# A change to a kernel

A Trainium2 kernel in raw Bass. Each change is traced through the code before it is run; then its result is given, and at the end why.

## The inputs

From the reference program:

~~~python
D_MODEL = 1024
BATCH = 1
SEQ = 512
DEPTH = 1
CHUNK = 64
SG_BLOCK = 128
A_WIDTH = 1024
A_GROUPS = 8
A_GROUP_DIM = A_WIDTH // A_GROUPS
B_WIDTH = 1024
B_GROUPS = 8
CONV_WIDTH = 3
D_FF = 4 * D_MODEL
N_BRANCHES = 2
EPS = 1e-6
IN_COLS = 2 * A_WIDTH + 3 * B_WIDTH + N_BRANCHES * D_MODEL
Q_BLOCK = 128
SB_HEAD_DIM = 64
SB_HEADS = (D_MODEL // 2) // SB_HEAD_DIM
SB_WIDTH = SB_HEADS * SB_HEAD_DIM
GLA_HEADS = 4
GLA_DV = (D_MODEL // 2) // GLA_HEADS
GLA_DK = GLA_DV // 2
GLA_VWIDTH = GLA_HEADS * GLA_DV
GLA_KWIDTH = GLA_HEADS * GLA_DK
GLA_GATE_RANK = 16
GLA_TAU = 16.0
MIX_WIDTH = SB_WIDTH + GLA_VWIDTH
D_FF_2 = 2816
N_MOD = 6
IN_SPLITS = (SB_WIDTH, SB_WIDTH, SB_WIDTH,
             GLA_KWIDTH, GLA_KWIDTH, GLA_VWIDTH,
             GLA_VWIDTH, GLA_GATE_RANK)
IN_WIDTH = sum(IN_SPLITS)
_drawn_inputs = setup_inputs
def setup_inputs(seed=0):
    out = dict(first_inputs(seed))
    for name, value in second_inputs(seed + 1).items():
        if name != "x":
            out[name + "_2"] = value
    return out
def setup_inputs(seed=0):
    import zlib
    import numpy as np
    out = dict(_drawn_inputs(seed))
    spreads = {}
    factors = {'b_gate': 8.0,
     'g_norm1_2': 2.686,
     'g_gla_out_2': 6.492,
     'g_norm2_2': 3.897,
     'b_conv_2': 8.0,
     'g_final_2': 2.878}
    for name, (base, spread) in spreads.items():
        noise = np.random.default_rng([zlib.crc32(name.encode()), seed]).standard_normal(out[name].shape)
        drawn = base * np.exp(spread * noise) if base else spread * noise
        out[name] = __import__('jax').numpy.asarray(drawn.astype(out[name].dtype))
    for name, factor in factors.items():
        out[name] = (out[name] * factor).astype(out[name].dtype)
    return out
~~~

## The kernel

This version passes the check below. Parts that the changes do not touch are left out, as marked.

~~~python
from contextlib import ExitStack
import concourse.bass as bass
from concourse import mybir
P = 128
S = 512
D = 1024
KT = D // P
UNIT = 256
NBLK = S // P
EPS = 1e-6
F2 = 2816
SB_HEADS, SB_DIM = 8, 64
GLA_HEADS, DK, DV, CHUNK = 4, 64, 128, 64
NCH = S // CHUNK
RANK = 16
TAU = 16.0
# ... lines 17 to 21 left out
ACT = mybir.ActivationFunctionType
QUADS = [("v", 2), ("u", 2), ("ga", 2), ("pa", 2), ("cg", 2), ("xs", 2), ("bg", 2), ("gb", 2), ("pb", 2),
         ("out", 2), ("ff", 16), ("w2", 6), ("out2", 2), ("mlp", 12), ("last_up", 3), ("last_down", 2)]
FIRST = {}
# ... lines 26 to 37 stand in the diff
C_NMIX, C_BGATE, C_NV, C_CONV, C_NFF, C_C, C_NFIN = 0, 8, 24, 32, 56, 64, 72
C_BADA, C_G1, C_BFG, C_GGLA, C_G2, C_GFIN = 128, 176, 184, 186, 190, 198
C_WCONV, C_BCONV = 256, 388
F2T = 2 * F2 // P
# ... lines 42 to 51 left out
MIX_TILE = {kind: t for t, kind in enumerate(MIX_TILES)}
# ... lines 53 to 90 left out
def build(nc, a, out):
    ctx = ExitStack()
    with ctx:
        def sb(name, cols, dt=F32, parts=P):
            return ctx.enter_context(nc.sbuf_tensor(name, [parts, cols], dt))
        def sem(name):
            return ctx.enter_context(nc.semaphore(name))
# ... lines 98 to 103 left out
        hi1 = sb("operand_hi1", KT * S, F32R)
        lo1 = sb("operand_lo1", KT * S, F32R)
# ... lines 106 to 110 left out
        gates = sb("gates", KT * S)
# ... lines 112 to 114 left out
        table = sb("vector_table", 512)
# ... lines 116 to 119 left out
        spread = sb("inverse_rms_diagonals", S)
        rms = sb("rms_by_token", 2 * NBLK)
        tA = [sb(f"value{j}", S) for j in range(2)]
        tB = sb("evacuated", 2 * S)
        yb = sb("conv_or_gate", 4 * S)
        shared = sb("ada_or_attention", 6 * S)
        acc = sb("ada_sums", ADA)
        stat = sb("v_stats", 3 * NBLK)
        decay = sb("decay", 2 * NCH)
        raw_gf = sb("raw_gf", KT * RANK)
        ident = sb("identity", P)
# ... lines 131 to 136 left out
        before = sb("key_before_query", P)
        epsc = sb("eps", 1)
        def banks(name, n):
            return ctx.enter_context(nc.psum_tensor(name, [P, n * S], F32))[:, :]
        ps = [banks(f"bank{k}", 1) for k in range(2)]
        two_banks, two_aux = banks("bank23", 2), banks("aux01", 2)
        ps += [two_banks[:, k * S:(k + 1) * S] for k in range(2)]
        aux = [two_aux[:, k * S:(k + 1) * S] for k in range(2)] + [banks(f"aux{k}", 1) for k in (2, 3)]
        Z = [two_aux, two_banks]
# ... lines 146 to 151 left out
        gf_t = yb[0:RANK, S:2 * S]
        wfg = yb[0:RANK, 0:2 * P]
# ... lines 154 to 158 left out
        vec_rows = shared[:, 0:4 * P]
        ws_rows = kept[:, 1024:2048]
        ssum3 = yb[:, 2 * S:3 * S]
        one = ones[:, 0:1]
        sq3 = [yb[:, S:2 * S], yb[:, 3 * S:4 * S]]
        scaled = [tA[0][:, :], tA[1][:, :], gk[0], gk[1]]
# ... lines 165 to 182 stand in the diff
        value, act_hi, operand = sem("value"), sem("act_hi"), sem("operand")
        sq_done, sum_added, sq3_done, sum3_added, norm_summed, rms_done, inv_done, norm_spread = (
            sem(n) for n in ("sq_done", "sum_added", "sq3_done", "sum3_added", "norm_summed", "rms_done", "inv_done",
                             "norm_spread"))
        v_turned, v_kept, v_sumsq, v_rms, v_inv, v_normed = (
            sem(n) for n in ("v_turned", "v_kept", "v_sumsq", "v_rms", "v_inv", "v_normed"))
# ... lines 189 to 195 stand in the diff
            sem(n) for n in ("g_abs", "g_exp", "g_log", "g_sp", "g_cum", "g_rest", "g_dec", "k_dec", "g_state",
                             "o_sq", "g_inv", "g_scaled"))
        reset_ready, gate_done = sem("reset_ready"), sem("gate_done")
        z_done, z_low, z_exp, z_log, sp_raw, sp_done, tri_done, w_exp, w_masked, pv_done, later_done = (
            sem(n) for n in ("z_done", "z_low", "z_exp", "z_log", "sp_raw", "sp_done", "tri_done", "w_exp",
                             "w_masked", "pv_done", "later_done"))
        attn_hi, attn_lo = sem("attn_hi"), sem("attn_lo")
        out_turned, out_kept, out_written = sem("out_turned"), sem("out_kept"), sem("out_written")
        block = ctx.enter_context(nc.Block())
        F = FIRST
        MIX_Q = F["w2"]
        LAST_K = (F2 - 2 * D) // P
# ... lines 208 to 212 left out
            if kind == 0:
                return buf.rearrange("p (e b n) -> p e b n", e=HEADS_AT_ONCE, n=2 * P)[:, :, :, 0:P]
            return heads(buf, 0, P)
        def mix_slot(kind):
# ... lines 217 to 223 stand in the diff
        def rows(w):
            return w.rearrange("(k p) n -> p k n", p=P)
# ... lines 226 to 232 stand in the diff
            def unit(q, j, w, row_tile, column, k_tiles=KT):
                if not (isinstance(q, int) and q == 0):
                    sp.wait_ge(w_lo_done, 4 * (q - 1) + 2 * j + 2)
                sp.dma_start(raw[j][:, 0:k_tiles * UNIT].rearrange("p (k n) -> p k n", n=UNIT),
                             rows(w)[:, bass.ds(row_tile, k_tiles), bass.ds(column, UNIT)])\
                  .then_inc(raw_landed[j], 16)
            def columns(q0, w, c0, n=2):
                with sp.Fori(0, n) as i:
                    for j in range(2):
# ... lines 242 to 247 stand in the diff
            columns(F["u"], w_in, 0)
            columns(F["ga"], w_in, 5 * D)
            columns(F["pa"], a["w_proj_a"][0], 0)
            columns(F["cg"], w_in, 3 * D)
            columns(F["xs"], w_in, 4 * D)
            columns(F["bg"], w_in, 2 * D)
            columns(F["gb"], w_in, 6 * D)
            columns(F["pb"], a["w_proj_b"][0], 0)
            columns(F["out"], a["w_out"][0], 0)
            with sp.Fori(0, 4) as c:
                for part in range(2):
                    with sp.Fori(0, 2) as i:
                        q = F["ff"] + 4 * c + 2 * part + i
# ... lines 261 to 290 left out
        def _(pool):
            pool.memset(ident[:, :], 0.0).then_inc(masks_begun, 1)
# ... lines 293 to 295 left out
            pool.affine_select(out=ident[:, :], in_=ident[:, :], compare_op=ALU.not_equal, fill=1.0, base=0,
# ... lines 297 to 300 left out
                               pattern=[[1, P]], channel_multiplier=-1).then_inc(consts, 1)
            pool.memset(ones[:, :], 1.0).then_inc(consts, 1)
            pool.memset(mean_w, 1.0 / D).then_inc(consts, 1)
            pool.memset(eps_sq, EPS * EPS).then_inc(consts, 1)
# ... lines 305 to 310 stand in the diff
            pool.dma_start(wfg, a["w_fg2_2"][0]).then_inc(small_loaded, 16)
            pool.dma_start(raw_gf[:, :].rearrange("p (k n) -> p k n", n=RANK),
                           rows(a["w_in_2"][0])[:, :, 6 * S:6 * S + RANK]).then_inc(small_loaded, 16)
            with pool.Fori(0, 16) as piece:
# ... lines 315 to 324 left out
        def _(pe):
            def stream(q, tiles, op, ready=None, k_tiles=KT, first=0, last=None, free=None, bank=None):
                last = k_tiles if last is None else last
                if first == 0:
                    for k in tiles:
                        pe.wait_ge(w_lo_done, 4 * q + k + 1)
                        if free is not None:
                            pe.wait_ge(*free)
                        elif not (isinstance(q, int) and q == 0):
                            pe.wait_ge(bank_read[k], q)
                a_hi, a_lo = OP[op]
                for kt in range(first, last):
                    if ready is not None:
                        ready(kt)
                    ah, al = a_hi[:, kt * S:(kt + 1) * S], a_lo[:, kt * S:(kt + 1) * S]
                    for k in tiles:
                        wh, wl = w_hi[k][:, kt * P:(kt + 1) * P], w_lo[k][:, kt * P:(kt + 1) * P]
                        dst = ps[k] if bank is None else bank
                        pe.matmul(dst[:, :], wh, ah, start=(kt == 0), stop=False)
                        pe.matmul(dst[:, :], wh, al, start=False, stop=False)
                        mm = pe.matmul(dst[:, :], wl, ah, start=False, stop=(kt == k_tiles - 1))
                        if kt == k_tiles - 1:
                            mm.then_inc(tile_done, 1)
# ... lines 348 to 351 left out
            def made(base):
                return lambda kt: pe.wait_ge(operand, base + kt + 1)
# ... lines 354 to 356 left out
            def ada_turn(piece):
                pe.wait_ge(ada_step, 1 + KT * piece)
                for m in range(3):
                    mm = pe.matmul(aux[3][:, bass.ds(3 * piece + m, 1)], acc[:, m * P:(m + 1) * P], one,
# ... lines 361 to 368 left out
            def turn(dst, src, signal):
                for b in range(NBLK):
                    mm = pe.transpose(dst[:, b * P:(b + 1) * P], src[:, b * P:(b + 1) * P], ident[:, :])
                mm.then_inc(signal, 1)
            def sum_squares(norm):
                if norm == "between":
                    pe.wait_ge(sum_added, summed(norm, 9))
                    for b in range(NBLK):
                        mm = pe.matmul(aux[0][:, b:b + 1], ssum[:, b * P:(b + 1) * P], mean_w, start=True, stop=True)
                    mm.then_inc(norm_summed, 1)
                    return
                if norm == "n3":
                    pe.wait_ge(sum3_added, 8)
                    sums, last = ssum3, sq3[1]
                else:
                    pe.wait_ge(sum_added, summed(norm, 8))
                    sums, last = ssum[:, :], tb(1)
                for b in range(NBLK):
                    pe.matmul(aux[0][:, b:b + 1], sums[:, b * P:(b + 1) * P], mean_w, start=(b == 0), stop=False,
                              skip_group_check=True)
                if norm == "n3":
                    pe.wait_ge(sq3_done, 8)
                else:
                    pe.wait_ge(sq_done, 8 * SUM[norm] + 8)
                for b in range(NBLK):
                    mm = pe.matmul(aux[0][:, b:b + 1], last[:, b * P:(b + 1) * P], mean_w, start=False,
                                   stop=(b == NBLK - 1), skip_group_check=True)
                mm.then_inc(norm_summed, 1)
            def spread_rms(norm, bank=1):
                pe.wait_ge(inv_done, NORM[norm] + 1)
                for b in range(NBLK):
                    mm = pe.matmul(aux[bank][:, b * P:(b + 1) * P],
# ... lines 401 to 406 stand in the diff
                if d >= 4:
                    pe.wait_ge(x_kept, d - 3)
                for b in range(NBLK):
# ... lines 410 to 428 stand in the diff
            def mix(g):
                if g == 0:
                    pe.wait_ge(ws_kept, 3)
                    pe.wait_ge(v_normed, NBLK)
                if g >= 2:
                    pe.wait_ge(mix_biased, g - 1)
                for b in range(NBLK):
# ... lines 436 to 447 stand in the diff
                if n >= 3:
                    mix(n - 3)
            for g in range(5, 8):
                mix(g)
            pe.wait_ge(late_loaded, 9 * 16)
            for g, n in ((1, 78), (2, P), (3, 3 * F2T - P + F2T)):
                mm = pe.transpose(aux[2][:, g * P:g * P + n], vec_rows[0:n, g * P:(g + 1) * P], ident[0:n, 0:n])
            mm.then_inc(rows_turned, 1)
            quads_and_ada("ga", 0, MADE["n1"], 0)
            quads_and_ada("pa", 1, MADE["u"], 2)
            quads_and_ada("cg", 0, MADE["n1"], 4)
            quads("xs", 0, MADE["n1"])
            quads_and_ada("bg", 0, MADE["n1"], 6)
            quads_and_ada("gb", 0, MADE["n1"], 8)
            quads("pb", 1, MADE["bg"])
# ... lines 463 to 499 left out
            def turn_into_aux2(src):
                for b in range(NBLK):
                    mm = pe.transpose(aux[2][:, b * P:(b + 1) * P], src[:, b * P:(b + 1) * P], ident[:, :])
                return mm
            def low_rank():
                pe.wait_ge(gf_lo, 1)
                for kt in range(KT):
# ... lines 507 to 510 left out
                    mm = pe.matmul(aux[2][0:RANK, :], wl, ah, start=False, stop=(kt == KT - 1))
                return mm
            def chunk_products(r):
                pair, par = r // 2, r % 2
                half = slice(par * CHUNK, (par + 1) * CHUNK)
                for b in range(NBLK):
                    for e in range(2):
                        h = 2 * pair + e
                        mm = pe.matmul(aux[2][e * DK:(e + 1) * DK, b * P:(b + 1) * P],
# ... lines 520 to 522 left out
            def read_states(h):
                part = slice(h % 2 * DK, (h % 2 + 1) * DK)
                for n in range(NCH):
                    st = (h // 2 * NCH + n) * DV
                    mm = pe.matmul(aux[2][:, n * CHUNK:(n + 1) * CHUNK], states[part, st:st + DV],
# ... lines 528 to 531 left out
            for event in MIXER:
# ... lines 533 to 568 left out
                elif kind == "z":
# ... lines 570 to 575 left out
                    for i, t0, cols, c0 in blocks:
                        for e in range(HEADS_AT_ONCE):
                            part = slice(e * SB_DIM, (e + 1) * SB_DIM)
                            mm = pe.matmul(Z[n % 2][:, e * S + c0:e * S + c0 + cols], k_t[part, t0:t0 + P], q_t[part, t0:S],
                                           start=(c0 == 0), stop=True, skip_group_check=True)
                    mm.then_inc(z_done, 1)
                elif kind == "tri":
# ... lines 583 to 590 left out
                    for e in range(HEADS_AT_ONCE):
# ... lines 592 to 596 left out
                        mm = pe.matmul(zb[:, e * S + P:e * S + P + cols], neg_one[:, :], old,
                                       start=False, stop=True, skip_group_check=True)
                    mm.then_inc(tri_done, 1)
                elif kind == "pv":
# ... lines 601 to 607 left out
                    for i, t0, cols, c0 in blocks:
                        for e in range(HEADS_AT_ONCE):
                            h = HEADS_AT_ONCE * pair + e
                            mm = pe.matmul(aux[3][e * SB_DIM:(e + 1) * SB_DIM, t0:S],
# ... lines 612 to 642 left out
        def _(act):
            def weights(q, k, k_tiles=KT):
                if k % 2 == 0:
                    act.wait_ge(raw_landed[k // 2], 16 * (q + 1))
                if not (isinstance(q, int) and q == 0):
                    act.wait_ge(tile_done, 4 * (q - 1) + k + 1)
                src = raw[k // 2][:, 0:k_tiles * UNIT].rearrange("p (k n) -> p k n", n=UNIT)
                act.activation(w_hi[k][:, 0:k_tiles * P].rearrange("p (k n) -> p k n", n=P),
                               src[:, :, k % 2 * P:(k % 2 + 1) * P], ACT.Copy).then_inc(w_hi_done, 1)
            def round_operand(op, n, src, shift=None):
                if shift is None:
                    act.activation(tile(OP[op][0], n), src, ACT.Copy).then_inc(act_hi, 1)
                else:
                    act.activation(tile(OP[op][0], n), src, ACT.Identity, bias=shift).then_inc(act_hi, 1)
            def square(norm, n, slot):
                act.wait_ge(sum_added, summed(norm, max(n, 1)))
                act.activation(tb(slot), tile(x, n), ACT.Square).then_inc(sq_done, 1)
# ... lines 660 to 666 stand in the diff
                    meanwhile()
                if op is not None:
                    for n in range(KT):
                        act.wait_ge(value, VALUED[name] + n + 1)
                        round_operand(op, n, tA[n % 2][:, :], None if shift is None else mod[:, shift + n:shift + n + 1])
            vec = vec_rows.rearrange("p (g c) -> p g c", g=4)
# ... lines 673 to 713 stand in the diff
                    act.wait_ge(v_kept, 8)
                    for b in range(NBLK):
                        if b > 0:
                            act.wait_ge(v_sumsq, b)
                        act.activation(tB[:, :], kept[:, b * D:(b + 1) * D], ACT.Square,
                                       accum_out=stat[:, b:b + 1]).then_inc(v_sumsq, 1)
                    act.wait_ge(v_sumsq, NBLK)
                    act.activation(stat[:, NBLK:2 * NBLK], stat[:, 0:NBLK], ACT.Sqrt, bias=epsc[:, :],
                                   scale=1.0 / D).then_inc(v_rms, 1)
                act.wait_ge(tile_done, 4 * q + k + 1)
                act.activation(tile(gates, n), ps[k][:, :], ACT.Gelu).then_inc(bank_read[k], 1)
                weights(q + 1, k)
                if n >= 3:
                    act.wait_ge(value, VALUED["u"] + n - 2)
                    round_operand(1, n - 3, tA[(n - 3) % 2][:, :])
            for n in range(5, 8):
                act.wait_ge(value, VALUED["u"] + n + 1)
# ... lines 731 to 738 left out
            def sigmoid(c0):
                return lambda n, q, k: act.activation(tile(gates, n), ps[k][:, :], ACT.Sigmoid,
                                                      bias=col(c0 + n)).then_inc(bank_read[k], 1)
            def to_operand(op):
                def work(n, q, k):
                    act.wait_ge(bank_read[k], q + 1)
                    round_operand(op, n, tA[k % 2][:, :])
                return work
            def scale_last_tap(n, q, k):
                act.wait_ge(bank_read[k], q + 1)
                act.activation(tile(gates, n), tA[k % 2][:, :], ACT.Copy, scale=col(C_CONV + 2 * KT + n)).then_inc(tap0, 1)
            def projected(n, q, k):
                act.wait_ge(value, VALUED["pb"] + n + 1)
                round_operand(0, n, tA[k % 2][:, :])
            def square_x(name):
                def work(n, q, k):
                    act.wait_ge(bank_read[k], q + 1)
                    act.wait_ge(sum_added, summed(name, n))
                    act.activation(tb(k % 2), tile(x, n), ACT.Square).then_inc(sq_done, 1)
# ... lines 758 to 769 stand in the diff
            phase("cg", lambda n, q, k: act.activation(tile(gates, n), ps[k][:, :], ACT.Copy).then_inc(bank_read[k], 1))
            phase("xs", scale_last_tap)
            phase("bg", to_operand(1))
            phase("gb", sigmoid(C_BGATE + KT))
            phase("pb", projected)
            phase("out", square_and_round_x)
            norm("n2", None)
            keep_rms("n2")
            def first_layer(c):
                with act.Fori(0, 2) as i:
                    for k in range(4):
                        q = F["ff"] + 4 * c + i
                        weights(q + 1, k)
                        n = KT * c + 4 * i + k
                        act.wait_ge(operand, MADE["ff"] + n - 1)
                        act.wait_ge(bank_read[k], q + 1)
                        act.activation(tA[k % 2][:, :], tb(k % 2), ACT.Square).then_inc(value, 1)
# ... lines 787 to 812 left out
            for event in MIXER:
# ... lines 814 to 848 left out
                elif kind == "fg" and n > 0:
# ... lines 850 to 855 left out
                    act.activation(decay[:, p * NCH:(p + 1) * NCH], gate_e[p][:, CHUNK - 1:S:CHUNK], ACT.Exp,
                                   scale=-1.0 / TAU).then_inc(g_dec, 1)
# ... lines 858 to 894 left out
            def up_tile(q, k, val, n, conv_count, silu_count, value_count):
                ct = val if k < 2 else F2T // 2 + val
                act.activation(yb[:, k * S:(k + 1) * S], ps[k][:, :], ACT.Identity, bias=col(C_BCONV + ct),
                               scale=col(C_WCONV + 2 * F2T + ct)).then_inc(tap0, 1)
# ... lines 899 to 929 left out
        def _(dve):
            def weights(q, k, k_tiles=KT):
                dve.wait_ge(w_hi_done, 4 * q + k + 1)
                src = raw[k // 2][:, 0:k_tiles * UNIT].rearrange("p (k n) -> p k n", n=UNIT)
                dve.tensor_tensor(w_lo[k][:, 0:k_tiles * P].rearrange("p (k n) -> p k n", n=P),
                                  src[:, :, k % 2 * P:(k % 2 + 1) * P],
                                  w_hi[k][:, 0:k_tiles * P].bitcast(F32).rearrange("p (k n) -> p k n", n=P),
                                  ALU.subtract).then_inc(w_lo_done, 1)
            def rest(op, n, src, made_before, shift=None, settle=True):
                dve.wait_ge(act_hi, made_before + 1)
                hi, lo = tile(OP[op][0], n).bitcast(F32), tile(OP[op][1], n)
                if shift is None:
                    dve.tensor_tensor(lo, src, hi, ALU.subtract).then_inc(operand, 1)
                else:
                    dve.scalar_tensor_tensor(out=lo, in0=src, scalar=shift, in1=hi, op0=ALU.add,
                                             op1=ALU.subtract).then_inc(operand, 1)
                if settle:
                    dve.wait_ge(operand, made_before + 1)
            def clear_sum():
                dve.memset(ssum[:, :], 0.0).then_inc(sum_added, 1)
            def add_square(name, n, slot):
                count = SUM[name]
                dve.wait_ge(sq_done, 8 * count + n + 1)
                dve.wait_ge(sum_added, summed(name, n + 1))
                dve.tensor_tensor(ssum[:, :], ssum[:, :], tb(slot), ALU.add).then_inc(sum_added, 1)
            def invert_rms(name, meanwhile=None):
                dve.wait_ge(rms_done, NORM[name] + 1)
                dve.reciprocal(rms[:, NBLK:2 * NBLK], rms[:, 0:NBLK]).then_inc(inv_done, 1)
                if meanwhile is not None:
                    meanwhile()
                dve.wait_ge(norm_spread, NORM[name] + 1)
            def norm(name, op, gain, shift=None, meanwhile=None):
                invert_rms(name, meanwhile)
                def split(n):
                    rest(op, n, tA[n % 2][:, :], MADE[name] + n, None if shift is None else mod[:, shift + n:shift + n + 1])
                for n in range(KT):
                    if op is None and n >= 2:
                        dve.wait_ge(out_turned, n - 1)
                    dve.scalar_tensor_tensor(out=tA[n % 2][:, :], in0=tile(x, n), scalar=gain(n), in1=aux[1][:, :],
                                             op0=ALU.mult, op1=ALU.mult).then_inc(value, 1)
                    if op is not None and n >= 1:
# ... lines 971 to 990 stand in the diff
                src = aux[2 + g][:, :].rearrange("p (g i) -> p g i", g=4)
                dve.tensor_copy(wv[:, 4 * g:4 * g + 4, :], src).then_inc(ws_kept, 1)
            dve.wait_ge(ws_kept, 2)
            dve.memset(wv[CHUNK:P, :, 0:CHUNK], 0.0).then_inc(ws_kept, 1)
            def keep_v(n):
                dve.wait_ge(v_turned, n + 1)
                dve.tensor_copy(kept[:, :].rearrange("p (b n) -> p b n", b=NBLK)[:, :, n * P:(n + 1) * P],
                                aux[n % 2][:, :].rearrange("p (b n) -> p b n", b=NBLK)).then_inc(v_kept, 1)
            def mixed_value(g):
                if g == 0:
                    dve.wait_ge(small_loaded, 48)
                dve.wait_ge(mixed, g + 1)
                bias = mixb[:, g * P:(g + 1) * P].unsqueeze(1).to_broadcast([P, NBLK, P])
                dve.scalar_tensor_tensor(out=tA[g % 2][:, :].rearrange("p (b n) -> p b n", b=NBLK),
                                         in0=aux[g % 2][:, :].rearrange("p (b n) -> p b n", b=NBLK),
                                         scalar=col(C_NV + g), in1=bias, op0=ALU.mult, op1=ALU.add).then_inc(mix_biased, 1)
                dve.wait_ge(mix_biased, g + 1)
                dve.wait_ge(bank_read[g % 4], F["u"] + g // 4 + 1)
# ... lines 1009 to 1019 stand in the diff
                    keep_v(7)
                if n == 1:
                    dve.wait_ge(v_rms, 1)
                    dve.reciprocal(stat[:, 2 * NBLK:3 * NBLK], stat[:, NBLK:2 * NBLK]).then_inc(v_inv, 1)
                    dve.wait_ge(v_inv, 1)
                    for b in range(NBLK):
                        dve.tensor_scalar(kept[:, b * D:(b + 1) * D], kept[:, b * D:(b + 1) * D],
                                          stat[:, 2 * NBLK + b:2 * NBLK + b + 1], None, ALU.mult).then_inc(v_normed, 1)
                weights(q + 1, k)
                if n >= 3:
                    mixed_value(n - 3)
            for g in range(5, 8):
                mixed_value(g)
            dve.wait_ge(rows_turned, 2)
            dve.tensor_copy(table[:, 128:206], aux[2][:, 128:206])
            dve.tensor_copy(table[:, 256:432], aux[2][:, 256:432]).then_inc(table_kept, 1)
            dve.wait_ge(table_kept, 2)
            dve.memset(acc[:, :], 0.0).then_inc(ada_step, 1)
            def ada(piece, kts):
                if kts[0] == 0:
                    dve.wait_ge(ada_landed, 16 * (piece + 1))
                    dve.wait_ge(ada_turned, piece + 1)
                for kt in kts:
                    src = ada_raw[:, kt * ADA:(kt + 1) * ADA]
                    if kt == 0:
                        dve.tensor_scalar(acc[:, :], src, cvec[:, kt:kt + 1], None, ALU.mult).then_inc(ada_step, 1)
                    else:
                        dve.wait_ge(ada_step, 1 + KT * piece + kt)
                        dve.scalar_tensor_tensor(out=acc[:, :], in0=src, scalar=cvec[:, kt:kt + 1], in1=acc[:, :],
                                                 op0=ALU.mult, op1=ALU.add).then_inc(ada_step, 1)
            ADA_PART = {1: range(0, 4), 2: range(4, KT)}
            def quad(name, i, work, after, piece=None, all_weights=True):
                for k in range(4):
                    q = F[name] + i
                    if work is not None:
                        dve.wait_ge(tile_done, 4 * q + k + 1)
# ... lines 1056 to 1098 left out
            phase("xs", product(to_value, lambda n: tile(gates, n)), taps)
            phase("bg", gate_conv, lambda n, q, k: rest(1, n, tA[k % 2][:, :], MADE["bg"] + n), piece=6)
            phase("gb", None, piece=8)
            phase("pb", product(to_value, lambda n: tile(gates, n)), add_kept)
            clear_sum()
            def split_x(n):
                dve.wait_ge(act_hi, MADE["n2"] + n + 1)
                dve.scalar_tensor_tensor(out=tile(OP[1][1], n), in0=tile(x, n), scalar=col(C_NFF + n),
                                         in1=tile(OP[1][0], n).bitcast(F32), op0=ALU.mult,
                                         op1=ALU.subtract).then_inc(operand, 1)
            def split_and_sum(n, q, k):
                dve.wait_ge(bank_read[k], q + 1)
                split_x(n)
                all_but_last_square("n2")(n, q, k)
# ... lines 1113 to 1119 stand in the diff
                    dve.wait_ge(tile_done, 4 * q + k + 1)
                    dve.wait_ge(value, VALUED["ff"] + KT * c + n - 1)
                    dve.scalar_tensor_tensor(out=tb(k % 2), in0=ps[k][:, :], scalar=0.0, in1=spread[:, :],
                                             op0=ALU.max, op1=ALU.mult).then_inc(bank_read[k], 1)
                    if n > 0:
                        rest(0, n - 1, tA[(n - 1) % 2][:, :], MADE["ff"] + KT * c + n - 1)
                    weights(q + 1, k)
                    if n == KT - 1:
                        rest(0, n, tA[n % 2][:, :], MADE["ff"] + KT * c + n, settle=False)
            def second_layer(c, i):
                for k in range(4):
                    q = F["ff"] + 4 * c + 2 + i
                    dve.wait_ge(tile_done, 4 * q + k + 1)
# ... lines 1133 to 1356 left out
~~~

## The check

Each version is built for the chip and then run in the instruction-level simulator with its race detector on. The run must end, and the outputs must be finite and agree with the reference within bounds. A version can fail by a data race, a semaphore race, a deadlock, NaN or inf, wrong values, a read of memory that it has not written, or a refusal by the build. The simulator fills memory that was never written with NaN and refuses most reads of bytes that still belong to an earlier tile.

## Change 1, to the kernel above

~~~diff
--- before.py
+++ after.py
@@ -26,12 +26,12 @@
 for _name, _n in QUADS:
     FIRST[_name] = sum(n for _, n in QUADS[:len(FIRST)])
 NQ = sum(n for _, n in QUADS)
-OPERANDS = [("n1", 8), ("u", 8), ("bg", 8), ("pb", 8), ("n2", 8), ("ff", 32), ("n3", 8), ("gla", 4),
+OPERANDS = [("x0", 8), ("n1", 8), ("u", 8), ("bg", 8), ("pb", 8), ("n2", 8), ("ff", 32), ("n3", 8), ("gla", 4),
             ("n4", 8), ("mlp", 16), ("last", 6)]
 MADE = {}
 for _name, _n in OPERANDS:
     MADE[_name] = sum(n for _, n in OPERANDS[:len(MADE)])
-VALUES = [(name, n) for name, n in OPERANDS if name not in ("bg", "n2")] + [("final", 8)]
+VALUES = [(name, n) for name, n in OPERANDS if name not in ("x0", "bg", "n2")] + [("final", 8)]
 VALUED = {}
 for _name, _n in VALUES:
     VALUED[_name] = sum(n for _, n in VALUES[:len(VALUED)])
@@ -165,18 +165,20 @@
         mean_w, eps_sq = (columns2[:, n:n + 1] for n in range(2))
         def tb(j):
             return tB[:, j * S:(j + 1) * S]
-        X_BANKS = [aux[3], ps[3], ps[2], ps[1]]
+        X_BANKS = [aux[3], ps[3], ps[2], aux[2]]
+        normed = [yb[:, 2 * S:3 * S], yb[:, 3 * S:4 * S]]
         def tile(buf, n):
             return buf[:, bass.ds(n * S, S)]
         def col(c, n=1):
             return table[:, bass.ds(c, n)]
-        vec_loaded, late_loaded, ws_loaded, small_loaded = (
-            sem(n) for n in ("vec_loaded", "late_loaded", "ws_loaded", "small_loaded"))
+        gain_loaded, vec_loaded, late_loaded, ws_loaded, small_loaded = (
+            sem(n) for n in ("gain_loaded", "vec_loaded", "late_loaded", "ws_loaded", "small_loaded"))
         x_loaded = [sem(f"x_loaded{c}") for c in range(4)]
         consts, masks_begun = sem("consts"), sem("masks_begun")
         rows_turned, table_kept, ws_turned, ws_kept, x_turned, x_kept = (
             sem(n) for n in ("rows_turned", "table_kept", "ws_turned", "ws_kept", "x_turned", "x_kept"))
         c_ready, gain2_done = sem("c_ready"), sem("gain2_done")
+        x_sumsq, v_gelu = sem("x_sumsq"), sem("v_gelu")
         raw_landed = [sem(f"raw_landed{j}") for j in range(2)]
         w_hi_done, w_lo_done, tile_done = sem("w_hi_done"), sem("w_lo_done"), sem("tile_done")
         bank_read = [sem(f"bank_read{k}") for k in range(4)]
@@ -189,7 +191,7 @@
         mixed, mix_biased, tap0, tap1, tap2 = (sem(n) for n in ("mixed", "mix_biased", "tap0", "tap1", "tap2"))
         ada_landed, ada_step, ada_turned, mod_done = (sem(n) for n in ("ada_landed", "ada_step", "ada_turned", "mod_done"))
         silu_done = sem("silu_done")
-        n2_rms_kept = sem("n2_rms_kept")
+        rms_kept = sem("rms_kept")
         aux2_filled, aux2_read = sem("aux2_filled"), sem("aux2_read")
         gf_hi, gf_lo = sem("gf_hi"), sem("gf_lo")
         g_abs, g_exp, g_log, g_sp, g_cum, g_rest, g_dec, k_dec, g_state, o_sq, g_inv, g_scaled = (
@@ -217,7 +219,7 @@
             t = MIX_TILE[kind]
             return bank_read[t % 4], MIX_Q + t // 4 + 1
         NORM = {name: n for n, name in enumerate(["n1", "n2", "n3", "between", "n4", "final"])}
-        SUM = {name: n for n, name in enumerate(["n1", "n2", "between", "n4", "final"])}
+        SUM = {name: n for n, name in enumerate(["n2", "between", "n4", "final"])}
         def summed(name, n):
             whole = [m for m in SUM if SUM[m] < SUM[name]]
             return sum(9 if m == "between" else 8 for m in whole) + n
@@ -226,7 +228,7 @@
         @block.sync
         def _(sp):
             xt = a["x"][0].rearrange("(b p) n -> p b n", p=P)
-            for c in range(4):
+            def load_x(c):
                 cs = slice(c * 2 * P, (c + 1) * 2 * P)
                 sp.dma_start(gates[:, :].rearrange("p (b n) -> p b n", b=NBLK)[:, :, cs], xt[:, :, cs])\
                   .then_inc(x_loaded[c], 16)
@@ -242,6 +244,8 @@
                         unit(q0 + i, j, w, 0, c0 + 2 * UNIT * i + UNIT * j)
             w_in = a["w_in"][0]
             for j in range(2):
+                load_x(2 * j)
+                load_x(2 * j + 1)
                 unit(0, j, w_in, 0, D + UNIT * j)
             for j in range(2):
                 unit(1, j, w_in, 0, D + 2 * UNIT + UNIT * j)
@@ -305,6 +309,7 @@
             pool.memset(mean_h[:, :], 1.0 / DV).then_inc(consts, 1)
             pool.memset(neg_one[:, :], -1.0).then_inc(consts, 1)
             pool.memset(epsc[:, :], EPS).then_inc(consts, 1)
+            pool.wait_ge(x_loaded[3], 16)
             pool.dma_start(ws_rows.rearrange("p (g j) -> p g j", g=8),
                            a["w_s"][0].rearrange("g i j -> i g j")).then_inc(ws_loaded, 16)
             pool.dma_start(mixb[:, :], a["b_s"][0].rearrange("g i -> (g i)").partition_broadcast(P)).then_inc(small_loaded, 16)
@@ -401,6 +406,8 @@
                                    rms[:, NBLK + b:NBLK + b + 1].to_broadcast([P, P]), ident[:, :], start=True, stop=True)
                 mm.then_inc(norm_spread, 1)
             pe.wait_ge(consts, 9)
+            pe.wait_ge(gain_loaded, 16)
+            pe.transpose(aux[1][:, 0:KT], vec_rows[0:KT, 0:P], ident[0:KT, 0:KT]).then_inc(rows_turned, 1)
             for d in range(KT):
                 if d % 2 == 0:
                     pe.wait_ge(x_loaded[d // 2], 16)
@@ -410,19 +417,14 @@
                     mm = pe.transpose(X_BANKS[d % 4][:, b * P:(b + 1) * P],
                                       gates[:, b * D + d * P:b * D + (d + 1) * P], ident[:, :])
                 mm.then_inc(x_turned, 1)
-            pe.wait_ge(vec_loaded, 7 * 16)
-            pe.transpose(aux[1][:, 0:80], vec_rows[0:80, 0:P], ident[0:80, 0:80]).then_inc(rows_turned, 1)
-            pe.wait_ge(ws_loaded, 16)
-            for g in range(8):
-                bank = aux[2] if g < 4 else aux[3]
-                if g == 4:
-                    pe.wait_ge(x_kept, 5)
-                mm = pe.transpose(bank[:, g % 4 * P:(g % 4 + 1) * P], ws_rows[:, g * P:(g + 1) * P], ident[:, :])
-            mm.then_inc(ws_turned, 1)
-            sum_squares("n1")
-            spread_rms("n1")
+            def turn_spatial_weights():
+                pe.wait_ge(ws_loaded, 16)
+                for g in range(8):
+                    mm = pe.transpose(aux[2 + g // 4][:, g % 4 * P:(g % 4 + 1) * P], ws_rows[:, g * P:(g + 1) * P],
+                                      ident[:, :])
+                mm.then_inc(ws_turned, 1)
             def v_turn(n):
-                pe.wait_ge(bank_read[n % 4], n // 4 + 1)
+                pe.wait_ge(v_gelu, n + 1)
                 if n >= 2:
                     pe.wait_ge(v_kept, n - 1)
                 turn(aux[n % 2], tb(n % 2), v_turned)
@@ -436,12 +438,19 @@
                     mm = pe.matmul(aux[g % 2][:, b * P:(b + 1) * P], kept[:, b * D + g * P:b * D + (g + 1) * P],
                                    mixw[:, g * P:(g + 1) * P], start=True, stop=True)
                 mm.then_inc(mixed, 1)
-            stream(0, (0, 1), 0, made(MADE["n1"]))
+            stream(0, (0, 1), 1, made(MADE["x0"]), first=0, last=7)
+            pe.wait_ge(vec_loaded, 6 * 16)
+            pe.wait_ge(table_kept, 1)
+            pe.transpose(aux[0][:, 0:80], vec_rows[0:80, 0:P], ident[0:80, 0:80]).then_inc(rows_turned, 1)
+            spread_rms("n1")
+            stream(0, (0, 1), 1, made(MADE["x0"]), first=7)
+            turn_spatial_weights()
+            pe.wait_ge(table_kept, 2)
             for n in range(2, 8):
-                stream(n // 4, (n % 4,), 0)
+                stream(n // 4, (n % 4,), 1)
                 v_turn(n - 2)
             for n in range(8):
-                stream(F["u"] + n // 4, (n % 4,), 0)
+                stream(F["u"] + n // 4, (n % 4,), 0, made(MADE["n1"]) if n == 0 else None)
                 if n == 0:
                     v_turn(6)
                     v_turn(7)
@@ -660,7 +669,7 @@
             def norm(name, op, shift=None, meanwhile=None, preload=True):
                 if preload:
                     act.preload_act_table(ACT.Sqrt)
-                act.wait_ge(norm_summed, NORM[name] + 1)
+                act.wait_ge(norm_summed, NORM[name])
                 act.activation(rms[:, 0:NBLK], aux[0][:, 0:NBLK], ACT.Sqrt,
                                bias=eps_sq if name == "n3" else epsc[:, :]).then_inc(rms_done, 1)
                 if meanwhile is not None:
@@ -673,41 +682,65 @@
             def load_rows(group, row, v, n):
                 act.dma_start(vec[row:row + n, group, :], v.rearrange("(r c) -> r c", c=P))\
                    .then_inc(vec_loaded if group == 0 else late_loaded, 16)
-            load_rows(0, 0, a["norm_mix_g"][0], 8)
+            act.dma_start(vec[0:KT, 0, :], a["norm_mix_g"][0].rearrange("(r c) -> r c", c=P)).then_inc(gain_loaded, 16)
             load_rows(0, 8, a["b_gate"][0], 16)
             load_rows(0, 24, a["norm_v_g"][0], 8)
             load_rows(0, 32, a["conv_w"][0].rearrange("k n -> (k n)"), 24)
             load_rows(0, 56, a["norm_ff_g"][0], 8)
             load_rows(0, 64, a["c_2"][0], 8)
             load_rows(0, 72, a["norm_final_g"], 8)
+            act.preload_act_table(ACT.Sqrt)
             act.wait_ge(consts, 9)
-            for d in range(KT):
+            act.wait_ge(table_kept, 1)
+            def scale_x(d):
                 act.wait_ge(x_kept, d + 1)
-                square("n1", d, d % 2)
+                act.activation(tile(hi1, d), tile(x, d), ACT.Copy, scale=col(C_NMIX + d)).then_inc(act_hi, 1)
+            for d in range(4):
+                scale_x(d)
             for k in range(2):
                 weights(0, k)
-            norm("n1", 0, meanwhile=lambda: [weights(0, k) for k in (2, 3)])
-            load_rows(1, 0, a["b_ada_2"][0], 48)
-            load_rows(1, 48, a["g_norm1_2"][0], 8)
-            load_rows(1, 56, a["b_fg2_2"][0], 2)
-            load_rows(1, 58, a["g_gla_out_2"][0], 4)
-            load_rows(1, 62, a["g_norm2_2"][0], 8)
-            load_rows(1, 70, a["g_final_2"], 8)
-            w_conv = a["w_conv_2"][0].rearrange("k n -> (k n)")
-            load_rows(2, 0, w_conv[0:P * P], P)
-            load_rows(3, 0, w_conv[P * P:], 3 * F2T - P)
-            load_rows(3, 3 * F2T - P, a["b_conv_2"][0], F2T)
+            for d in range(4, KT):
+                scale_x(d)
+            for b in range(NBLK):
+                if b > 0:
+                    act.wait_ge(x_sumsq, b)
+                act.activation(tB[:, :], gates[:, b * D:(b + 1) * D], ACT.Square,
+                               accum_out=stat[:, b:b + 1]).then_inc(x_sumsq, 1)
+            act.wait_ge(x_sumsq, NBLK)
+            act.activation(rms[:, 0:NBLK], stat[:, 0:NBLK], ACT.Sqrt, bias=epsc[:, :], scale=1.0 / D).then_inc(rms_done, 1)
+            for k in (2, 3):
+                weights(0, k)
+            def keep_rms(name):
+                act.wait_ge(norm_spread, NORM[name] + 1)
+                act.activation(spread[:, :], aux[1][:, :], ACT.Copy).then_inc(rms_kept, 1)
+            keep_rms("n1")
+            act.wait_ge(table_kept, 2)
             act.activation(gain2[:, :], col(C_NFIN, KT), ACT.Square).then_inc(gain2_done, 1)
             act.wait_ge(gain2_done, 1)
             act.activation(gain2[:, :], gain2[:, :], ACT.Sqrt, bias=epsc[:, :]).then_inc(gain2_done, 1)
             act.activation(cvec[:, :], col(C_C, KT), ACT.Silu).then_inc(c_ready, 1)
+            def round_normed(n):
+                act.wait_ge(value, VALUED["n1"] + n + 1)
+                round_operand(0, n, normed[n % 2])
             for n in range(8):
                 q, k = n // 4, n % 4
-                act.wait_ge(tile_done, n + 1)
+                act.wait_ge(bank_read[k], q + 1)
                 if n >= 2:
                     act.wait_ge(v_turned, n - 1)
-                act.activation(tb(n % 2), ps[k][:, :], ACT.Gelu).then_inc(bank_read[k], 1)
+                act.activation(tb(n % 2), tA[n % 2][:, :], ACT.Gelu).then_inc(v_gelu, 1)
                 weights(q + 1, k)
+                if n == 1:
+                    load_rows(1, 0, a["b_ada_2"][0], 48)
+                    load_rows(1, 48, a["g_norm1_2"][0], 8)
+                    load_rows(1, 56, a["b_fg2_2"][0], 2)
+                    load_rows(1, 58, a["g_gla_out_2"][0], 4)
+                    load_rows(1, 62, a["g_norm2_2"][0], 8)
+                    load_rows(1, 70, a["g_final_2"], 8)
+                    w_conv = a["w_conv_2"][0].rearrange("k n -> (k n)")
+                    load_rows(2, 0, w_conv[0:P * P], P)
+                    load_rows(3, 0, w_conv[P * P:], 3 * F2T - P)
+                    load_rows(3, 3 * F2T - P, a["b_conv_2"][0], F2T)
+                round_normed(n)
             for n in range(8):
                 q, k = F["u"] + n // 4, n % 4
                 if n == 1:
@@ -758,12 +791,9 @@
                 return work
             def square_and_round_x(n, q, k):
                 act.wait_ge(bank_read[k], q + 1)
-                act.wait_ge(sum_added, 9 * SUM["n2"] + n)
+                act.wait_ge(sum_added, 1 + n)
                 act.activation(tb(k % 2), tile(x, n), ACT.Square).then_inc(sq_done, 1)
                 act.activation(tile(OP[1][0], n), tile(x, n), ACT.Copy, scale=col(C_NFF + n)).then_inc(act_hi, 1)
-            def keep_rms(name):
-                act.wait_ge(norm_spread, NORM[name] + 1)
-                act.activation(spread[:, :], aux[1][:, :], ACT.Copy).then_inc(n2_rms_kept, 1)
             nothing = lambda n, q, k: None
             phase("ga", sigmoid(C_BGATE))
             phase("pa", nothing)
@@ -971,20 +1001,46 @@
                         split(n - 1)
                 if op is not None:
                     split(KT - 1)
-            clear_sum()
-            for d in range(KT):
+            dve.wait_ge(rows_turned, 1)
+            dve.tensor_copy(table[:, 0:KT], aux[1][:, 0:KT]).then_inc(table_kept, 1)
+            dve.wait_ge(table_kept, 1)
+            def keep_x(d):
                 dve.wait_ge(x_turned, d + 1)
                 dve.tensor_copy(tile(x, d), X_BANKS[d % 4][:, :]).then_inc(x_kept, 1)
+            def split_scaled_x(d):
+                dve.wait_ge(act_hi, MADE["x0"] + d + 1)
+                dve.scalar_tensor_tensor(out=tile(lo1, d), in0=tile(x, d), scalar=col(C_NMIX + d),
+                                         in1=tile(hi1, d).bitcast(F32), op0=ALU.mult, op1=ALU.subtract).then_inc(operand, 1)
+            for d in range(4):
+                keep_x(d)
                 if d >= 1:
-                    add_square("n1", d - 1, (d - 1) % 2)
-            dve.wait_ge(rows_turned, 1)
-            dve.tensor_copy(table[:, 0:80], aux[1][:, 0:80]).then_inc(table_kept, 1)
+                    split_scaled_x(d - 1)
+            split_scaled_x(3)
             for k in range(2):
                 weights(0, k)
-            dve.wait_ge(table_kept, 1)
-            norm("n1", 0, lambda n: col(C_NMIX + n))
+            for d in range(4, KT):
+                keep_x(d)
+                if d >= 5:
+                    split_scaled_x(d - 1)
+            split_scaled_x(7)
+            dve.wait_ge(rms_done, 1)
+            dve.reciprocal(rms[:, NBLK:2 * NBLK], rms[:, 0:NBLK]).then_inc(inv_done, 1)
             for k in (2, 3):
                 weights(0, k)
+            dve.wait_ge(rows_turned, 2)
+            dve.tensor_copy(table[:, KT:80], aux[0][:, KT:80]).then_inc(table_kept, 1)
+            def scale_v(n):
+                dve.wait_ge(tile_done, n + 1)
+                if n == 0:
+                    dve.wait_ge(rms_kept, 1)
+                if n >= 2:
+                    dve.wait_ge(v_gelu, n - 1)
+                dve.tensor_tensor(tA[n % 2][:, :], ps[n % 4][:, :], spread[:, :], ALU.mult).then_inc(bank_read[n % 4], 1)
+            def make_n1(n):
+                dve.scalar_tensor_tensor(out=normed[n % 2], in0=tile(x, n), scalar=col(C_NMIX + n), in1=spread[:, :],
+                                         op0=ALU.mult, op1=ALU.mult).then_inc(value, 1)
+            for n in range(2):
+                scale_v(n)
             dve.wait_ge(ws_turned, 1)
             wv = mixw[:, :].rearrange("p (g i) -> p g i", g=8)
             for g in range(2):
@@ -1009,11 +1065,15 @@
                 dve.tensor_tensor(tA[g % 2][:, :], tA[g % 2][:, :], tile(gates, g), ALU.mult).then_inc(value, 1)
                 rest(1, g, tA[g % 2][:, :], MADE["u"] + g)
             for n in range(8):
-                if n >= 1:
-                    weights((n - 1) // 4 + 1, (n - 1) % 4)
+                if n >= 2:
+                    scale_v(n)
+                weights(n // 4 + 1, n % 4)
                 if n >= 1:
                     keep_v(n - 1)
-            weights(2, 3)
+                make_n1(n)
+                if n >= 1:
+                    rest(0, n - 1, normed[(n - 1) % 2], MADE["n1"] + n - 1)
+            rest(0, 7, normed[1], MADE["n1"] + 7)
             for n in range(8):
                 q, k = F["u"] + n // 4, n % 4
                 if n == 0:
@@ -1113,7 +1173,7 @@
             for i in range(2):
                 quad("out", i, grow_x, split_and_sum)
             invert_rms("n2")
-            dve.wait_ge(n2_rms_kept, 1)
+            dve.wait_ge(rms_kept, 2)
             def first_layer(c, i):
                 for k in range(4):
                     q, n = F["ff"] + 4 * c + i, 4 * i + k
~~~

### Trace

1. Hunks in order.
 - OPERANDS gains "x0" (8), so MADE["n1"] = 8. VALUES excludes it, so VALUED["n1"] = 0.
 - X_BANKS ends in aux[2]. `normed` is yb columns 1024:2048. New semaphores are gain_loaded, x_sumsq, v_gelu and rms_kept.
 - SUM loses "n1".
 - The sync queue issues x through `load_x` between units.
 - Pool waits for x_loaded[3] before loading ws_rows.
 - PE gets a gain transpose into aux[1] that raises rows_turned. The spatial turn becomes a function. The v streams use operand 1, and the first u stream gets `made(MADE["n1"])`.
 - ACT `norm` waits for NORM[name]. The ACT start is rewritten with scale_x, sums over gates, keep_rms, Gelu from tA, and round_normed. The late row loads move to n == 1. `square_and_round_x` waits for 1 + n.
 - DVE gets keep_x, split_scaled_x, scale_v, make_n1 and a new v loop. Before "ff" it waits `rms_kept, 2`.

2. Norm counts. Does dropping the "n1" squares upset later norms? norm_summed is first raised for n2, and ACT waits for NORM["n2"] = 1. rms_done and inv_done are still raised once for n1, so n2's waits at 2 stand. `summed("n2", n)` is now n. The clear gives 1 and seven adds give 8. `square_and_round_x` waits for 1 + n, from 1 up to 8, which is the old 9 + n less the eight n1 increments. These agree.

3. Start of x. PE turns d = 0..3 into aux[3], ps[3], ps[2], aux[2], and d = 4 waits for x_kept 1. The gain transpose uses aux[1], and DVE copies it to table 0:8 (table_kept 1). ACT waits for that before scale_x(0) reads col(0). split_scaled_x(d) waits for act_hi d + 1 and raises operand to d + 1. PE's first stream waits for operand 1..7 and later 8. The 8th comes after keep_x(7), so aux[2], aux[3], ps[2] and ps[3] are free for the spatial turn and for tiles 2 and 3.

4. Weights 0 and 1. ACT makes them after scale_x(3), and DVE makes the low parts after split_scaled_x(3). Neither waits for PE's first product, so the first stream starts.

5. RMS. ACT squares gates in four blocks into tB, with x_sumsq separating them. It waits for 4, takes the root into rms 0:4 and raises rms_done. DVE inverts. PE has waited for table_kept 1 before spread_rms overwrites aux[1]. For the second transpose into aux[0], vec_loaded is awaited at 96, which is the six remaining group-0 loads. DVE copies it (table_kept 2), and PE waits for that before v_turn(0) writes aux[0]. Ordered.

6. Buffers of the v loop. Is `normed[0]` rewritten too soon? make_n1(2) follows rest(0, 0) with its settle wait, and that rest waited for act_hi 9, raised by ACT's read of normed[0]. Closed. tA[0] is rewritten by scale_v(2) only after v_gelu 1, so the Gelu has read it. Closed.

7. The v loop, first trips. At n = 0 DVE does weights(1, 0) and make_n1(0). At n = 1 it does weights(1, 1), then keep_v(0), which waits for v_turned 1. PE gives that in v_turn(0) after tile 2, whose weights(0, 2) were made earlier. v_turn(0) needs v_gelu 1, which ACT raises after bank_read[0] = 1. Then make_n1(1), and rest(0, 0) raises operand to 9.

8. Middle trip, n = 4. DVE does scale_v(4), weights(2, 0), then keep_v(3), which needs v_turned 4. v_turn(3) follows stream tile 5. Tile 5 needs w_lo_done 6, from weights(1, 1) at trip n = 1, and bank_read[1] >= 1, from scale_v(1). Both hold. rest(0, 3) raises operand to 12.

9. Trip n = 6. keep_v(5) waits for v_turned 6. v_turn(5) is the last call of PE's `for n in range(2, 8)`, after tile 7. Tile 7's weights came at n = 3. This passes. make_n1(6) and rest(0, 5) follow, and operand stands at 8 + 6 = 14.

10. Last trip, n = 7. DVE does scale_v(7), weights(2, 3), then keep_v(6), whose first line is `dve.wait_ge(v_turned, n + 1)`, here 7. Who raises v_turned to 7? PE's v loop ends with v_turn(5). v_turn(6) stands in the u loop under `if n == 0:`, after `stream(F["u"] + n // 4, (n % 4,), 0, made(MADE["n1"]) if n == 0 else None)`. That stream calls `ready(kt)` for each kt with `pe.wait_ge(operand, base + kt + 1)` and base 8. kt = 5 needs 14 and passes. kt = 6 needs 15.

11. Can operand reach 15 otherwise? The 15th increment is rest(0, 6), which the DVE program places in trip n = 7 after keep_v(6) and make_n1(7). The 16th is `rest(0, 7, ...)` after the loop. Only `rest`, `split_scaled_x` and later splits raise operand, all on DVE, and those still to run are behind the blocked wait. v_turned is raised only in `turn` called from v_turn, on PE, and the calls still to run are behind the blocked stream. PE waits for operand 15 while DVE waits for v_turned 7. The Trainium skill's overview says each engine runs its own instruction stream and they synchronise only through semaphores, so neither can step past its wait. ACT cannot help: round_normed(7) waits for value 8, from make_n1(7), also behind keep_v(6).

12. Could the old structure suggest that this wait is harmless? Before the change, the u stream had no ready argument, since the first v stream had already waited for all of n1. Now n1 is made inside the v loop, so the dependency is new. The cycle holds whatever the timing.

13. A remaining place. rows_turned now counts gain, group 0 and late rows, so 3 in all. DVE after `mixed_value` still waits `rows_turned, 2` before copying aux[2][:, 128:206], and 2 is already met by the second early transpose. Of PE's signals, mixed_value(7) waits only for mix(7), which precedes PE's late transposes. That leaves the aux[2] read unordered with PE's write. `table_kept, 2` is equally stale. Pool's wait before the ada loads is in lines left out. This code lies behind the cycle in DVE's program.

14. Weighing. The cycle of steps 10 and 11 is certain on every schedule and comes before the stale aux[2] count of step 13. The forecast is that DVE stops at keep_v(6) and PE at kt = 6 of the first u tile, and the run never ends.

Verdict before the run: it deadlocks (chance of passing: 2 in 100).

### Result

The version deadlocked.

~~~text
DeadlockException: Deadlock detected!
simulate(): machine quiescent with 22 timeline(s) still parked — deadlock:
  core 0 I-5408: parked on SemWait { wait: SyncWait { sync_type: semaphore, id: 130, ant_name: Some("value"), wait_mode: sem_ge_imm, wait_value: Some(8), wait_reg: None }, receive_overhead_ns: 8 }
  core 0 I-7267: parked on SemWait { wait: SyncWait { sync_type: semaphore, id: 141, ant_name: Some("v_turned"), wait_mode: sem_ge_imm, wait_value: Some(7), wait_reg: None }, receive_overhead_ns: 7 }
  core 0 I-9587: parked on SemWait { wait: SyncWait { sync_type: semaphore, id: 124, ant_name: Some("w_lo_done"), wait_mode: sem_ge_reg, wait_value: None, wait_reg: Some("SP_tmp_98") }, receive_overhead_ns: 0 }
  core 0 I-960: parked on SemWait { wait: SyncWait { sync_type: semaphore, id: 132, ant_name: Some("operand"), wait_mode: sem_ge_imm, wait_value: Some(15), wait_reg: None }, receive_overhead_ns: 29 }
  core 0 I-9626: parked on SemWait { wait: SyncWait { sync_type: semaphore, id: 153, ant_name: Some("ada_step"), wait_mode: sem_ge_reg, wait_value: None, wait_reg: Some("Pool_tmp_590") }, receive_overhead_ns: 8 }
[cut]
~~~

## Trying a fix

Steps 10 and 11 found the cycle: `v_turned` 7 is DVE's wait in `keep_v(6)`, and `operand` 15 is PE's at kt = 6. The message is cut. `v_turn(6)` must precede the first u stream. Step 13's stale `rows_turned` and `table_kept` waits become 3.

~~~diff
--- before.py
+++ after.py
@@ -450,9 +450,8 @@
                 stream(n // 4, (n % 4,), 1)
                 v_turn(n - 2)
+            v_turn(6)
+            v_turn(7)
             for n in range(8):
                 stream(F["u"] + n // 4, (n % 4,), 0, made(MADE["n1"]) if n == 0 else None)
-                if n == 0:
-                    v_turn(6)
-                    v_turn(7)
                 if n >= 3:
                     mix(n - 3)
@@ -1091,8 +1090,8 @@
             for g in range(5, 8):
                 mixed_value(g)
-            dve.wait_ge(rows_turned, 2)
+            dve.wait_ge(rows_turned, 3)
             dve.tensor_copy(table[:, 128:206], aux[2][:, 128:206])
             dve.tensor_copy(table[:, 256:432], aux[2][:, 256:432]).then_inc(table_kept, 1)
-            dve.wait_ge(table_kept, 2)
+            dve.wait_ge(table_kept, 3)
             dve.memset(acc[:, :], 0.0).then_inc(ada_step, 1)
             def ada(piece, kts):
~~~

`v_turn(7)` needs `v_gelu` 8 and `v_kept` 6. `scale_v(7)` and `keep_v(5)` lead to them without any u tile, so DVE passes `keep_v(6)` and `operand` reaches 16. The counts of 3 match three row transposes and three table copies. The main risk is a left-out wait with a stale literal count, such as one on `norm_summed`, `rows_turned` or `table_kept`, or a left-out use of `yb`. Passing is more likely than not. Chance of passing: 64 in 100.

The patched version passed the check.

The run confirms the forecast; the patched version was not run on a chip. The patch cures the cycle. Its "must precede" is too strong: finishing `rest(0, 7, ...)` before `keep_v(6)` would also do, and `v_turn(7)` need not have moved. The first u tile gives up running ahead of both turns. "three table copies" is wrong: four copies, three increments. "three row transposes" is wrong too: five transposes, three increments, since the three late ones raise `rows_turned` once. The two waits raised to 3 were not tested alone.

## Why change 1 failed

An engine's wait is unsatisfiable when the increment that it needs stands, in another engine's program, behind a wait that only the first engine can release, and that release stands behind the first engine's own wait. This comes from the code and the message, backed by the Trainium skill's page on hangs, which lists unsatisfiable semaphore waits as a cause. In the earlier kernel `norm("n1", 0, ...)` completed before the v loop, so the u stream needed no wait. A chip would hang as well (not run).

The trace in hindsight. The forecast was right. Steps 10 and 11 decided it, and both hold. Step 13 named a second fault: `dve.wait_ge(rows_turned, 2)` before the `aux[2]` copy, and `dve.wait_ge(table_kept, 2)`, although the change adds one increment to each. The failing run stopped earlier and did not show it. The patched version does not have it, since both waits become 3; a version with only those stale counts was not run. Step 13 left the Pool wait before the ada loads to left-out lines, and the verdict did not rest on it.

To carry over. When a change moves the making of an operand into a loop that also waits on another engine, check the last trips. Where the consumer's wait for that operand stands before the signal that the loop awaits, either the loop must finish making the operand before it waits for that signal, or the consumer must give the signal before it waits for the operand.
